# A change to a kernel

A Trainium2 kernel in raw Bass. Each change is traced through the code before it is run; then its result is given, and at the end why.

## The inputs

From the reference program:

~~~python
D_MODEL = 1024
BATCH = 1
SEQ = 1024
DEPTH = 2
EPS = 1e-6
PLE_DIM = 256
D_FF = 4 * D_MODEL
N_EVEN = (DEPTH + 1) // 2
N_ODD = DEPTH // 2
S5_WIDTH = D_MODEL // 2
S5_GROUP = 16
S5_GROUPS = S5_WIDTH // S5_GROUP
S5_STATE = 64
HG_WIDTH = D_MODEL // 2
HG_HEADS = 4
HG_DK = HG_WIDTH // HG_HEADS
HG_DV = HG_WIDTH // HG_HEADS
HG_CHUNK = 64
EVEN_IN = S5_WIDTH + 4 * HG_WIDTH
N_Q_HEADS = 16
N_KV_HEADS = 4
HEAD_DIM = D_MODEL // N_Q_HEADS
Q_PER_KV = N_Q_HEADS // N_KV_HEADS
WINDOW = 128
ATT_BLOCK = WINDOW
ODD_IN = (N_Q_HEADS + 2 * N_KV_HEADS) * HEAD_DIM
kernel_name = "hybrid_s5_hgrn2_swa_sink_trunk"
~~~

The reference program's inputs, by name, type and shape:

~~~text
x: float32 [1, 1024, 1024]
p: float32 [2, 1, 1024, 256]
mix_norm: float32 [2, 1024]
mlp_norm: float32 [2, 1024]
ple_norm: float32 [2, 1024]
final_norm: float32 [1024]
w_in_even: float32 [1, 1024, 2560]
w_out_even: float32 [1, 1024, 1024]
s5_lam_re: float32 [1, 32, 64]
s5_lam_im: float32 [1, 32, 64]
s5_log_dt: float32 [1, 32]
s5_b_re: float32 [1, 32, 64, 16]
s5_b_im: float32 [1, 32, 64, 16]
s5_c_re: float32 [1, 32, 16, 64]
s5_c_im: float32 [1, 32, 16, 64]
s5_d: float32 [1, 32, 16]
s5_w_glu: float32 [1, 512, 512]
s5_b_glu: float32 [1, 512]
hgrn_lb_logits: float32 [1, 512]
hgrn_norm: float32 [1, 4, 128]
w_qkv_odd: float32 [1, 1024, 1536]
w_o_odd: float32 [1, 1024, 1024]
attn_sinks: float32 [1, 16]
w_mlp_in: float32 [2, 1024, 4096]
w_mlp_out: float32 [2, 4096, 1024]
w_ple_up: float32 [2, 256, 1024]
w_ple_gate: float32 [2, 1024, 1024]
~~~

## The kernel

This version passes the check below. Parts that the changes do not touch are left out, as marked.

~~~python
from contextlib import ExitStack, contextmanager
import numpy as np
import concourse.bass as bass
from concourse import mybir
F32, F32R = mybir.dt.float32, mybir.dt.float32r
ALU, ACT = mybir.AluOpType, mybir.ActivationFunctionType
X = mybir.AxisListType.X
P = 128
D, T, FF, PLE = 1024, 1024, 4096, 256
KT = D // P
NB = T // P
HALF = 512
EPS = 1e-6
# ... lines 14 to 30 left out
ROW = dict(mix=0, mlp=16, ple=32, final=48, head_norm=56, b_glu=60, lb=64, d=68, lam_re=72, lam_im=88)
N_ROWS = 104
# ... lines 33 to 48 left out
def build(nc, a, out):
    ctx = ExitStack()
    base = 16512
    def at(name, shape, dt, offset):
        return nc.alloc_sbuf_tensor_at(name, shape, dt, offset=offset)
    K = 1024
    H_AT, XAH_AT, XAL_AT, XBH_AT, XBL_AT = (base + i * 32 * K for i in range(5))
    RAW_AT = base + 160 * K
    W_AT = RAW_AT + 8 * K
    MISC_AT = W_AT + 16 * K
    H = at("residual", [P, KT, T], F32, H_AT)
    XAh, XAl = at("x_hi", [P, KT, T], F32R, XAH_AT), at("x_lo", [P, KT, T], F32R, XAL_AT)
    XBh, XBl = at("mid_hi", [P, KT, T], F32R, XBH_AT), at("mid_lo", [P, KT, T], F32R, XBL_AT)
    RAW = at("w_raw", [P, 2, KT * P], F32, RAW_AT)
    WH, WL = at("w_hi", [P, 2, KT * P], F32R, W_AT), at("w_lo", [P, 2, KT * P], F32R, W_AT + 8 * K)
    RSTD = at("rstd", [P, T], F32, MISC_AT)
    ST = [at(f"stage{i}", [P, T], F32, MISC_AT + (1 + i) * 4 * K) for i in range(4)]
    SUMSQ, SQ = ST[3], ST[2]
    small_at = [MISC_AT + 20 * K]
    def small(name, shape):
        n = -(-int(np.prod(shape[1:])) * 4 // 32) * 32
        o = small_at[0]
        small_at[0] += n
        assert small_at[0] <= 229368, small_at[0]
        return at(name, shape, F32, o)
    ident, ones = small("identity", [P, P]), small("ones", [P, P])
    COLS = small("vectors", [P, N_ROWS])
    dist = small("distance", [P, 2 * P])
    sink, slope = small("sinks", [P, QH]), small("neg_slopes", [P, QH])
# ... lines 78 to 83 stand in the diff
    U = at("s5_u", [P, GROUPS, CH], F32, H_AT)
    TOEP = at("s5_toeplitz", [P, GROUPS, P], F32, H_AT + 16 * K)
    EW = at("s5_end_weights", [P, PAIRS, 2, P], F32, XBH_AT)
    YS = at("s5_y_chunks", [P, GROUPS, CH], F32, XBH_AT)
    BA = at("s5_ba", [P, 2, PAIRS, L, GRP], F32, XBH_AT + 16 * K)
    GK = at("s5_kernel", [GRP, GROUPS, P], F32, XBH_AT + 16 * K)
    CR = at("s5_state", [P, 2, PAIRS, CH], F32, XBH_AT + 16 * K)
    ROT = at("s5_rotation", [P, 2, PAIRS, CH], F32, XBL_AT)
    CA = at("s5_ca", [P, 2, PAIRS, L, GRP], F32, XBL_AT + 16 * K)
    CROW = at("s5_c_rows", [P, 2, 2, P], F32, XBL_AT)
    BRAW = at("s5_b", [P, 2, PAIRS, GRP], F32, XBL_AT + 2 * K)
    BB = at("s5_bbar", [P, 2, PAIRS, GRP], F32, XBL_AT + 4 * K)
    C0 = at("s5_c", [P, 2, PAIRS, GRP], F32, XBL_AT + 6 * K)
    PW = at("s5_powers", [P, 2, PAIRS, L + 1], F32, XBL_AT + 8 * K)
    PR = at("s5_params", [P, 28, PAIRS], F32, XBL_AT + 10 * K)
    PT1 = at("s5_tmp", [P, 1024], F32, XBL_AT + 12 * K)
    YT = at("s5_y", [P, 4, T], F32, H_AT)
    UT = at("s5_ut", [P, 4, T], F32, H_AT + 16 * K)
    XS = at("x_tokens", [P, NB, D], F32, XBH_AT)
    ROWS = at("vector_rows", [N_ROWS, P], F32, MISC_AT + 4 * K)
    hg = XAH_AT
    QV = at("hg_qv", [P, 2, 2, HALF], F32, hg)
    G = at("hg_g", [P, T], F32, hg + 8 * K)
    LVL = at("hg_levels", [P, 2, 7, HALF], F32, hg + 12 * K)
    KK = at("hg_k", [P, 2, HALF], F32, hg + 40 * K)
    QB = at("hg_q_decayed", [P, 2, HALF], F32, hg + 44 * K)
    KD = at("hg_k_decayed", [P, 2, HALF], F32, hg + 48 * K)
    OUTH = at("hg_out", [P, 2, HALF], F32, hg + 52 * K)
    F = at("hg_f", [P, HALF], F32, hg + 56 * K)
    BC = at("hg_cumulative", [P, HALF], F32, hg + 58 * K)
    TA = at("hg_tmp_a", [P, HALF], F32, hg + 60 * K)
    TB = at("hg_tmp_b", [P, HALF], F32, hg + 62 * K)
    TC = at("hg_tmp_c", [P, HALF], F32, H_AT + 0)
    TD = at("hg_tmp_d", [P, HALF], F32, H_AT + 2 * K)
    PA = at("hg_squares", [P, HALF], F32, H_AT + 4 * K)
    PD = at("hg_product", [P, HALF], F32, H_AT + 6 * K)
    PC = at("hg_gate", [P, T], F32, H_AT + 8 * K)
    ENDS = at("hg_chunk_decay", [P, 2, HALF // P], F32, H_AT + 12 * K)
# ... lines 122 to 127 left out
    AQ = at("at_q", [P, 2, 2, T], F32, XAH_AT)
    AK = at("at_k", [P, 2, T], F32, XAH_AT + 16 * K)
    AV = at("at_v", [HD, 2, T], F32, XAH_AT + 24 * K)
    AVT = at("at_v_tokens", [P, 2, NB, HD], F32, XAL_AT)
    BIAS = at("at_bias", [P, 2, 4, 2 * P], F32, XAL_AT + 4 * K)
    SC = at("at_scores", [P, RING, 4, 2 * P], F32, XAL_AT + 12 * K)
    PT = at("at_probs_t", [P, 2, 4, P], F32, XAL_AT + 28 * K)
# ... lines 135 to 141 stand in the diff
    u_dram = dram("u_dram", [S5W, T])
    y_dram = dram("y_dram", [S5W, T])
    fqig_dram = dram("fqig_dram", [HEADS * 4 * P, T])
    qkv_dram = dram("qkv_dram", [12 * P, T])
    with ctx:
        PS = ctx.enter_context(nc.psum_tensor("ps", [P, 8, HALF], F32))
# ... lines 148 to 152 left out
        names = """acc_done acc_free acc_free_act w_hi_done w_ready x_hi_done x_ready mid_hi_done mid_ready
        h_ready sq_done sq_used sumsq_ready ss_done ss_read rcp_done rstd_done relu_sq_done
# ... lines 155 to 157 left out
        s5_t_zeroed s5_t_loaded s5_u_loaded s5_end_done s5_end_read s5_states_ready s5_y_done s5_y_copied s5_y_stored
        s5_yt_loaded lb_in lb_exp glu_tanh_in glu_tanh glu_zz glu_sig masks_ready
        hg_f_loaded hg_g_loaded hg_f hg_sigmoid_f hg_log_f hg_k_made hg_cumulated hg_to_end hg_exp_b hg_exp_end hg_level hg_level_exp
        hg_qv_scaled hg_decayed hg_levels hg_g_scaled hg_sigmoid_g hg_gate_made
# ... lines 162 to 168 stand in the diff
        x_loaded = [sem(f"x_loaded{i}") for i in range(NB)]
        hg_qv_loaded = [sem(f"hg_qv_loaded{i}") for i in range(2)]
        at_loaded = [sem(f"at_loaded{i}") for i in range(2)]
        out_stored = [sem(f"out_stored{i}") for i in range(2)]
        def free_of(u):
            if 4 <= u < 20:
                return S["acc_free_act"], u - 3
            return S["acc_free"], (u + 1 if u < 4 else u - 15)
        block = ctx.enter_context(nc.Block())
        @block.sync
        def _(sp):
            def load(b, need, src):
                if need is not None:
                    sp.wait_ge(S["w_ready"], need)
                dst = RAW[:, b, :].rearrange("p (k n) -> p k n", n=src.shape[-1])
                sp.dma_start(dst, src).then_inc(w_loaded[b], 16)
            def cols(w, c):
                return w[:, c].rearrange("(k p) n -> p k n", p=P)
            def run(s0, n, w, c0=0):
                with sp.Fori(0, n // 2) as i:
                    for b in range(2):
                        load(b, i * 2 + (s0 + b - 1), cols(w, bass.ds(i * 2 * P + (c0 + b * P), P)))
            def mlp(s0, i):
                w_in, w_out = a["w_mlp_in"][i], a["w_mlp_out"][i]
                with sp.Fori(0, 4) as c:
# ... lines 194 to 205 left out
            for t in range(NB):
                sp.dma_start(XS[:, t, :], a["x"][0, t * P:(t + 1) * P, :]).then_inc(x_loaded[t], 16)
# ... lines 208 to 221 left out
            for b in range(2):
                sp.wait_ge(spilled[b], 16 * 10)
            sp.wait_ge(S["acc_done"], 20)
            def hg_load(dst, hd, j, cols_, signal):
                sp.dma_start(dst, fqig_dram[bass.ds(hd * 4 * P + j * P, P), cols_]).then_inc(signal, 16)
# ... lines 227 to 235 left out
            sp.wait_ge(S["hg_f"], 1)
            f_load(0, 1)
            with sp.Fori(1, HEADS) as hd:
                for half in range(2):
                    sp.wait_ge(S["hg_f"], hd * 2 + half)
                    f_load(hd, half)
                    sp.wait_ge(S["hg_lvl_done"], hd * NB + (half - 1) * NB // 2)
                    qv_load(hd, half)
                    if half == 0:
                        sp.wait_ge(S["hg_gate_made"], hd)
                        hg_load(G[:, :], hd, 3, slice(0, T), S["hg_g_loaded"])
            sp.wait_ge(S["hg_y_low"], 2 * HEADS)
            sp.wait_ge(S["h_spilled"], 16)
            sp.dma_start(H[:, :, :], h_dram.rearrange("(k p) t -> p k t", p=P)).then_inc(S["h_restored"], 16)
            with sp.Fori(1, 4) as i:
                for b in range(2):
                    load(b, i * 2 + (22 + b - 1), cols(w, bass.ds(i * 256 + b * P, P)))
# ... lines 253 to 257 left out
            for b in range(2):
                load(b, SLAB["wo"] + b - 1, cols(w, slice(b * P, (b + 1) * P)))
            for b in range(2):
                sp.wait_ge(spilled[b], 16 * 16)
            for g in range(KVH):
                par = g % 2
                if g >= 2:
                    sp.wait_ge(S["at_vt_done"], g - 1 + CREDIT)
                    sp.wait_ge(S["at_qk_done"], (g - 1) * NB + CREDIT)
                q = qkv_dram[g * 256:(g + 1) * 256, :].rearrange("(j p) t -> p j t", p=P)
                sp.dma_start(AQ[:, par, :, :], q).then_inc(at_loaded[par], 16)
                for r in range(2):
                    k = qkv_dram[1024 + g * HD:1024 + (g + 1) * HD, :]
                    sp.dma_start(AK[r * HD:(r + 1) * HD, par, :], k).then_inc(at_loaded[par], 16)
                sp.dma_start(AV[:, par, :], qkv_dram[1280 + g * HD:1280 + (g + 1) * HD, :]).then_inc(at_loaded[par], 16)
            with sp.Fori(1, 4) as i:
                for b in range(2):
                    load(b, i * 2 + (SLAB["wo"] + b - 1), cols(w, bass.ds(i * 256 + b * P, P)))
            mlp(SLAB["mlp1"], 1)
# ... lines 277 to 284 stand in the diff
        def _(pool):
            own = Own(pool, S["pool_step"])
            own(pool.memset(ident[:, :], 1.0))
            own(pool.affine_select(out=ident[:, :], in_=ident[:, :], compare_op=ALU.is_equal, fill=0.0,
                                   base=0, pattern=[[-1, P]], channel_multiplier=1))
            pool.memset(ones[:, :], 1.0).then_inc(S["consts_ready"], 1)
# ... lines 291 to 298 left out
            def split(b, s, visit, used):
                pool.wait_ge(w_loaded[b], visit)
                if used is not None:
                    pool.wait_ge(S["acc_done"], used)
                pool.nop().then_inc(S["pool_passed"], 1)
                pool.tensor_copy(WH[:, b, :], RAW[:, b, :]).then_inc(S["w_hi_done"], 1)
                pool.wait_ge(S["w_hi_done"], s)
                pool.tensor_tensor(WL[:, b, :], RAW[:, b, :], WH[:, b, :].bitcast(F32), ALU.subtract).then_inc(S["w_ready"], 1)
            def one(s, used):
                split(s % 2, s + 1, 16 * (s // 2 + 1), used)
# ... lines 309 to 355 left out
            def heads_chunks(hd, last):
# ... lines 357 to 359 left out
                pool.tensor_tensor(G[:, :], G[:, :], RSTD[:, :], ALU.mult).then_inc(S["hg_g_scaled"], 1)
# ... lines 361 to 404 left out
        def _(pe):
            for name in "hg_o_done at_vt_done at_qk_done at_pt_done".split():
                pe.nop().then_inc(S[name], CREDIT)
# ... lines 408 to 418 left out
            def one(s, u, x, **kw):
                pe.wait_ge(S["w_ready"], s + 1)
                if u >= 2:
                    pe.wait_ge(*free_of(u - 2))
                unit(ACC[u % 2], whs[s % 2], wls[s % 2], *x, **kw)
            def run(s0, u0, n, x):
                with pe.Fori(0, n // 2) as i:
                    for b in range(2):
                        pe.wait_ge(S["w_ready"], i * 2 + (s0 + b + 1))
                        pe.wait_ge(free_of(u0)[0], i * 2 + (free_of(u0)[1] + b - 2))
# ... lines 429 to 432 left out
            def sum_squares(n):
                pe.wait_ge(S["sumsq_ready"], n + 1)
                for h in range(2):
                    ins = pe.matmul(PS[:, 4 + h, :], ones[:, :], SUMSQ[:, h * HALF:(h + 1) * HALF], start=True, stop=True)
                ins.then_inc(S["ss_done"], 1)
# ... lines 438 to 444 left out
            pe.transpose(PS[:, 0, 0:N_ROWS], ROWS[:, :], ident[0:N_ROWS, 0:N_ROWS]).then_inc(S["cols_done"], 1)
# ... lines 446 to 463 left out
            pe.wait_ge(S["ss_read"], 1)
# ... lines 465 to 534 left out
            for s in range(2):
                pe.wait_ge(S["w_ready"], 21 + s)
                wh = WH[:, s, :].rearrange("p (k n) -> p k n", n=256)
                wl = WL[:, s, :].rearrange("p (k n) -> p k n", n=256)
                for j in range(2):
                    u = 20 + 2 * s + j
                    pe.wait_ge(*free_of(u - 2))
                    unit(ACC[j], wh[:, :, j * P:(j + 1) * P], wl[:, :, j * P:(j + 1) * P], XBh, XBl, kts=4, k0=4,
                         ready=(lambda k: (S["mid_ready"], k + 1)) if u == 20 else None)
            for u in (22, 23):
                pe.wait_ge(*free_of(u))
            pe.wait_ge(S["s5_y_copied"], 8)
            pe.wait_ge(S["masks_ready"], 1)
            def head(hd):
                for c in range(NB + 1):
                    half, t, b = c // 4, slice(c % 4 * P, (c % 4 + 1) * P), c % 2
                    if c < NB:
# ... lines 552 to 555 left out
                        pe.transpose(PS[:, 3, P:2 * P], KD[:, half, t], ident[:, :]).then_inc(S["hg_tr"], 1)
# ... lines 557 to 585 left out
                    if c in (4, 7):
                        pe.wait_ge(S["hg_squares_made"], hd * 2 + (c // 4 if c == 4 else 2))
                        pe.matmul(PS[:, 1, :], ones[:, :], PA[:, :], start=True, stop=True).then_inc(S["hg_ss"], 1)
# ... lines 589 to 595 left out
            def mlp(name, norm, mid0):
                s, u = SLAB[name], UNIT[name]
                first_two(s, u, norm)
                run(s + 2, u + 2, 6, XA)
                def down_two(c):
                    for b in range(2):
                        pe.wait_ge(S["w_ready"], c * 16 + (s + 8 + b + 1))
                        pe.wait_ge(S["acc_free"], c * 16 + (free_of(u + 8)[1] + b - 2))
                        ready = (lambda k: (S["mid_ready"], c * 8 + (mid0 + k + 1))) if b == 0 else None
                        unit(ACC[b], whs[b], wls[b], *XB, ready=ready)
                def two(off, x):
                    for b in range(2):
                        pe.wait_ge(S["w_ready"], off + (s + b + 1))
                        pe.wait_ge(S["acc_free"], off + (free_of(u)[1] + b - 2))
# ... lines 610 to 613 left out
                        two(c * 16 + m * 2 + 10, XB)
                    with pe.Fori(0, 4) as m:
                        two(c * 16 + m * 2 + 16, XA)
                for b in range(2):
# ... lines 618 to 623 stand in the diff
                pe.wait_ge(S["p_loaded"], 16 * (i + 1))
                pe.wait_ge(S["ss_read"], norm + 1)
                for k in range(2):
                    for t in range(NB):
                        ins = pe.transpose(PS[:, 4 + 2 * k + t // 4, (t % 4) * P:(t % 4 + 1) * P],
                                           PIN[:, t, k * P:(k + 1) * P], ident[:, :])
# ... lines 630 to 635 stand in the diff
                    wl = WL[:, n, :].rearrange("p (k n) -> p k n", n=HALF)
                    if n == 0:
                        pe.wait_ge(S["p_ready"], 2 * (i + 1))
                    for j in range(4):
                        v = u + 4 * n + j
                        pe.wait_ge(*free_of(v - 2))
                        unit(ACC[v % 2], wh[:, :, j * P:(j + 1) * P], wl[:, :, j * P:(j + 1) * P], PTh, PTl, kts=2)
            mlp("mlp0", 1, 8)
            embed(0, 2)
            first_two(SLAB["qkv"], UNIT["qkv"], 3)
            run(SLAB["qkv"] + 2, UNIT["qkv"] + 2, 10, XA)
            for u in (122, 123):
                pe.wait_ge(*free_of(u))
            pe.wait_ge(S["ss_read"], 4)
            with pe.Fori(0, KVH // 2) as gp:
                def after(name, i):
                    pe.wait_ge(S[name], gp * BODY + (max(i + 1, 0) + CREDIT))
                def v_tokens(i):
                    par = i // NB
                    pe.wait_ge(at_loaded[par], gp * 64 + 64)
                    after("at_o_done_lo", i - AHEAD - 2)
                    pe.nop().then_inc(S["pe_passed"], 1)
                    for n in range(NB):
                        ins = pe.transpose(PS[:, 3, n * HD:(n + 1) * HD], AV[:, par, n * P:(n + 1) * P], ident[0:HD, 0:HD])
# ... lines 660 to 670 left out
                def transposes(i):
                    pe.wait_ge(S["at_norm"], gp * BODY + (i + 1))
                    after("at_pt_copied", i - 1)
                    for h in ((1,) if i % NB == 0 else (0, 1)):
                        for j in range(4):
                            ins = pe.transpose(PS[:, h, j * P:(j + 1) * P], SC[:, i % RING, j, h * P:(h + 1) * P], ident[:, :])
                    ins.then_inc(S["at_pt_done"], 1)
                def outputs(i):
                    par, n, b = i // NB, i % NB, i % 2
                    after("at_pt_copied", i)
                    after("at_o_done_lo", i - 2)
# ... lines 682 to 696 left out
                        outputs(i - AHEAD)
            pe.wait_ge(S["at_o_done_lo"], KVH * NB + CREDIT)
            one(SLAB["wo"], UNIT["wo"], XB)
            one(SLAB["wo"] + 1, UNIT["wo"] + 1, XB)
# ... lines 701 to 719 stand in the diff
                act.nop().then_inc(S[name], CREDIT)
            own = Own(act, S["act_step"])
            def fn(o, i, f, **kw):
                return act.activation(o, i, f, **kw)
# ... lines 724 to 726 left out
            def settle():
                act.nop().then_inc(S["act_passed"], 1)
            def rows(name, n, src):
                act.dma_start(ROWS[ROW[name]:ROW[name] + n, :], src).then_inc(S["rows_loaded"], 16)
# ... lines 731 to 733 left out
            rows("final", 8, a["final_norm"].rearrange("(k p) -> k p", p=P))
# ... lines 735 to 747 left out
                        act.dma_start(CROW[:, h, r, two * STATES:(two + 1) * STATES],
                                      a[c][0].rearrange("(h q two) c p -> h two q c p", h=2, two=2)[h, two])\
                            .then_inc(S["s5_raw_loaded"], 16)
            for t in range(NB):
# ... lines 752 to 764 stand in the diff
                act.wait_ge(S["rcp_done"], n + 1)
                fn(RSTD[:, :], ST[1][:, :], ACT.Sqrt).then_inc(S["rstd_done"], 1)
            finish(0, "mix", 0)
            act.dma_start(h_dram.rearrange("(k p) t -> p k t", p=P), H[:, :, :]).then_inc(S["h_spilled"], 16)
            root(0)
            for u in range(4):
                act.wait_ge(S["acc_free"], u + 1)
                act.dma_start(u_dram[u * P:(u + 1) * P, :], ST[u % 2][:, :]).then_inc(spilled[u % 2], 16)
# ... lines 773 to 778 left out
            for two in range(2):
                half = slice(two * STATES, (two + 1) * STATES)
                own(fn(PR[half, 1, :], log_dt[half, two::2], ACT.Exp))
            act.nop().then_inc(S["s5_act"], 1)
            act.wait_ge(S["s5_dve"], 2)
            fn(p(3), p(2), ACT.Exp)
            fn(p(4), p(2), ACT.Exp, scale=float(L)).then_inc(S["s5_act"], 1)
            act.wait_ge(S["s5_dve"], 3)
            fn(p(6), p(5), ACT.Sin)
            fn(p(7), p(5), ACT.Sin, scale=0.5).then_inc(S["s5_act"], 1)
            def head_unit(u):
# ... lines 790 to 792 left out
                fn(ST[b][:, :], flat(ACC[b]), ACT.Copy).then_inc(S["acc_free_act"], 1)
                act.wait_ge(S["acc_free_act"], u - 3)
                act.dma_start(fqig_dram[(u - 4) * P:(u - 3) * P, :], ST[b][:, :]).then_inc(spilled[b], 16)
# ... lines 796 to 801 left out
            def four(n):
                g0 = 8 * (n // 2) + n % 2
# ... lines 804 to 836 left out
            for k in range(4):
                act.wait_ge(S["glu_tanh_in"], k + 1)
                fn(ST[3][:, :], ST[2][:, :], ACT.Tanh).then_inc(S["glu_tanh"], 1)
                act.wait_ge(S["glu_zz"], k + 1)
                fn(XBh[:, 4 + k, :].rearrange("p (c j) -> p j c", j=L), YT[:, k, :].rearrange("p (j c) -> p j c", j=L),
                   ACT.Copy, scale=0.5).then_inc(S["mid_hi_done"], 1)
                if k < 3:
                    head_unit(17 + k)
            for m in range(4):
# ... lines 846 to 848 left out
                fn(ST[2][:, :], flat(ACC[m % 2]), ACT.Sigmoid, bias=col("b_glu", m)).then_inc(S["glu_sig"], 1)
                act.wait_ge(S["glu_zz"], 5 + m)
                fn(XBh[:, m, :], ST[3][:, :], ACT.Copy).then_inc(S["mid_hi_done"], 1)
# ... lines 852 to 889 left out
            def head(hd, last):
                for c in range(NB + 1):
                    half, b = c // 4, c % 2
                    if c < NB:
                        act.wait_ge(S["hg_tr"], hd * NB + (c + 1))
                        fn(VT[:, b, :], PS[:, 3, 0:P], ACT.Copy)
                        fn(KDT[:, b, :], PS[:, 3, P:2 * P], ACT.Copy).then_inc(S["hg_tr_copied"], 1)
                    if c:
                        act.wait_ge(S["hg_o_done"], hd * NB + (c + CREDIT))
                        o = (c - 1) % 4 * P
                        fn(OUTH[:, (c - 1) // 4, o:o + P], PS[:, 1 - b, 0:P], ACT.Copy).then_inc(S["hg_o_copied"], 1)
# ... lines 901 to 927 left out
            finish(1, "mlp", 0)
            def hidden(u, m):
                act.wait_ge(S["acc_free"], u)
                own(fn(ST[1][:, :], ST[0][:, :], ACT.Square))
                settle()
                fn(XBh[:, bass.ds(m, 1), :].rearrange("p a t -> p (a t)"), ST[1][:, :], ACT.Copy).then_inc(S["mid_hi_done"], 1)
            def mlp(name, norm_after, gain, g0):
                f0 = free_of(UNIT[name])[1]
# ... lines 936 to 941 left out
                finish(norm_after, gain, g0)
            def embed(i, norm, nroot, after):
                u0 = UNIT[f"gate{i}"]
                act.wait_ge(S["acc_done"], u0)
                act.dma_start(PIN[:, :, :], a["p"][i, 0].rearrange("(t p) e -> p t e", p=P)).then_inc(S["p_loaded"], 16)
                root(nroot)
                for m in range(KT):
                    act.wait_ge(S["acc_free"], free_of(u0)[1] + m)
                    fn(GATE[:, m, :], ST[m % 2][:, :], ACT.Sigmoid).then_inc(S["gate_done"], 1)
                    if m in (2, 3):
# ... lines 952 to 958 stand in the diff
            for u in range(12):
                act.wait_ge(S["acc_free"], free_of(UNIT["qkv"])[1] + u)
                act.dma_start(qkv_dram[u * P:(u + 1) * P, :], ST[u % 2][:, :]).then_inc(spilled[u % 2], 16)
            with act.Fori(0, KVH // 2) as gp:
                def v_copy(par):
                    act.wait_ge(S["at_vt_done"], gp * 2 + (par + 1 + CREDIT))
                    fn(AVT[:, par, :, :].rearrange("p n d -> p (n d)"), PS[:, 3, :], ACT.Copy).then_inc(S["at_vt_copied"], 1)
# ... lines 966 to 971 left out
                def probs(i):
                    halves = slice(1, 2) if i % NB == 0 else slice(0, 2)
                    act.wait_ge(S["at_pt_done"], gp * BODY + (i + 1 + CREDIT))
                    fn(PT[:, halves, :, :].rearrange("p h j t -> p (h j t)"),
                       PS[:, halves, :].rearrange("p h t -> p (h t)"), ACT.Copy).then_inc(S["at_pt_copied"], 1)
                def out_high(i):
# ... lines 978 to 980 left out
                    fn(XBh[:, bass.ds(gp * 4 + 2 * (i // NB), 2), n * P:(n + 1) * P],
                       PS[:, 2 + i % 2, 0:256].rearrange("p (j t) -> p j t", t=P), ACT.Copy).then_inc(S["at_o_hi"], 1)
                for i in range(BODY + AHEAD + 1):
# ... lines 984 to 986 left out
                        v_copy(i // NB)
                    if AHEAD <= i < BODY + AHEAD:
                        probs(i - AHEAD)
                    if i < BODY:
# ... lines 991 to 1004 stand in the diff
                dve.nop().then_inc(S[name], CREDIT)
            own = Own(dve, S["dve_step"])
            tt = dve.tensor_tensor
            dve.wait_ge(S["cols_done"], 1)
            dve.tensor_copy(COLS[:, :], PS[:, 0, 0:N_ROWS]).then_inc(S["cols_ready"], 1)
            for t in range(NB):
                dve.wait_ge(S["x_tr_done"], 2 * t + 1)
                dve.tensor_copy(H[:, 0:4, t * P:(t + 1) * P], PS[:, 4 + (2 * t) % 4, :].rearrange("p (k t) -> p k t", t=P))\
# ... lines 1013 to 1016 left out
            for _ in range(8):
                dve.nop().then_inc(S["h_ready"], 1)
            def tile(buf, m):
                return buf[:, m, :] if isinstance(m, int) else buf[:, bass.ds(m, 1), :].rearrange("p a t -> p (a t)")
            def add_squares(norm, m):
                dve.wait_ge(S["sq_done"], m + (8 * norm + 1))
                tt(SUMSQ[:, :], SUMSQ[:, :], SQ[:, :], ALU.add).then_inc(S["sq_used"], 1)
                dve.wait_ge(S["sq_used"], m + (8 * norm + 1 + CREDIT))
            def low(norm, m, g):
                dve.wait_ge(S["x_hi_done"], m + (8 * norm + 1))
                dve.scalar_tensor_tensor(tile(XAl, m), tile(H, m), COLS[:, bass.ds(m + g, 1)], tile(XAh, m).bitcast(F32),
                                         ALU.mult, ALU.subtract).then_inc(S["x_ready"], 1)
                add_squares(norm, m)
            def start_norm():
                own(dve.memset(SUMSQ[:, :], 0.0))
            def end_norm():
                dve.nop().then_inc(S["sumsq_ready"], 1)
            def variance(norm):
                dve.wait_ge(S["ss_done"], norm + 1)
                dve.tensor_scalar(ST[0][:, :], flat(PS[:, 4:6, :]), 1.0 / D, EPS, ALU.mult, ALU.add).then_inc(S["ss_read"], 1)
                dve.wait_ge(S["ss_read"], norm + 1)
            def rstd(norm, n):
                variance(norm)
                dve.reciprocal(ST[1][:, :], ST[0][:, :]).then_inc(S["rcp_done"], 1)
                dve.wait_ge(S["rstd_done"], n + 1)
# ... lines 1042 to 1045 left out
            tt(floor_[:, :], x4, x4, ALU.subtract).then_inc(S["lb_in"], 1)
# ... lines 1047 to 1051 left out
            for u in range(4):
# ... lines 1053 to 1055 left out
                tt(ST[u % 2][:, :].rearrange("p (j c) -> p j c", j=L), flat(ACC[u % 2]).rearrange("p (c j) -> p j c", j=L),
                   RSTD[:, :].rearrange("p (c j) -> p j c", j=L), ALU.mult).then_inc(S["acc_free"], 1)
# ... lines 1058 to 1074 left out
            dve.nop().then_inc(S["s5_dve"], 1)
# ... lines 1076 to 1078 left out
            dve.nop().then_inc(S["s5_dve"], 1)
# ... lines 1080 to 1088 left out
            dve.nop().then_inc(S["s5_dve"], 1)
# ... lines 1090 to 1120 left out
            dve.nop().then_inc(S["s5_ba_ready"], 1)
# ... lines 1122 to 1134 left out
            dve.nop().then_inc(S["s5_ca_ready"], 1)
            dve.wait_ge(S["h_spilled"], 16)
            own(dve.memset(TOEP[:, :, :], 0.0))
            dve.nop().then_inc(S["s5_t_zeroed"], 1)
# ... lines 1139 to 1160 left out
            for half in range(2):
# ... lines 1162 to 1169 left out
                dve.nop().then_inc(S["s5_end_read"], 1)
# ... lines 1171 to 1184 left out
            dve.nop().then_inc(S["s5_states_ready"], 1)
# ... lines 1186 to 1192 left out
            for k in range(4):
# ... lines 1194 to 1198 left out
                tt(ST[2][:, :], ST[2][:, :], y, ALU.mult).then_inc(S["glu_tanh_in"], 1)
                dve.wait_ge(S["glu_tanh"], k + 1)
                dve.scalar_tensor_tensor(y, ST[3][:, :], 1.0, y, ALU.add, ALU.mult).then_inc(S["glu_zz"], 1)
# ... lines 1202 to 1205 left out
            for m in range(4):
                dve.wait_ge(S["glu_sig"], m + 1)
                dve.nop().then_inc(S["acc_free"], 1)
                dve.scalar_tensor_tensor(ST[3][:, :].rearrange("p (c j) -> p c j", j=L), YT[:, m, :].rearrange("p (j c) -> p c j", j=L),
                                         0.5, ST[2][:, :].rearrange("p (c j) -> p c j", j=L), ALU.mult, ALU.mult).then_inc(S["glu_zz"], 1)
                dve.wait_ge(S["mid_hi_done"], 5 + m)
                tt(XBl[:, m, :], ST[3][:, :], XBh[:, m, :].bitcast(F32), ALU.subtract).then_inc(S["mid_ready"], 1)
# ... lines 1213 to 1297 left out
            def residual(u0, norm, gain, factor):
                start_norm()
                with dve.Fori(0, KT // 2) as i:
                    for b in range(2):
# ... lines 1302 to 1304 left out
                        if factor is None:
                            tt(h, flat(ACC[b]), h, ALU.add).then_inc(S["acc_free"], 1)
                            dve.wait_ge(S["acc_free"], i * 2 + (free_of(u0)[1] + b))
                        else:
                            tt(ST[0][:, :], flat(ACC[b]), factor, ALU.mult).then_inc(S["acc_free"], 1)
                            dve.wait_ge(S["acc_free"], i * 2 + (free_of(u0)[1] + b))
                            tt(h, h, ST[0][:, :], ALU.add).then_inc(S["h_ready"], 1)
                        if factor is None:
                            dve.nop().then_inc(S["h_ready"], 1)
                        low(norm, m, ROW[gain[0]] + gain[1])
                end_norm()
            def mlp(name, norm, mid0, after):
                u0 = UNIT[name]
                f0 = free_of(u0)[1]
                def up(c):
                    with dve.Fori(0, 4) as i:
                        for b in range(2):
                            off = c * 16 + i * 2 + b
                            dve.wait_ge(S["acc_done"], off + (u0 + 1))
                            dve.tensor_scalar(ST[0][:, :], flat(ACC[b]), 0.0, None, ALU.max).then_inc(S["acc_free"], 1)
                            dve.wait_ge(S["mid_hi_done"], c * 8 + i * 2 + (mid0 + b + 1))
                            tt(tile(XBl, i * 2 + b), ST[1][:, :], tile(XBh, i * 2 + b).bitcast(F32), ALU.subtract).then_inc(S["mid_ready"], 1)
                def down(c):
                    base_ = own.n
                    with dve.Fori(0, 4) as i:
                        for b in range(2):
                            off = c * 16 + i * 2 + b
                            dve.wait_ge(S["acc_done"], off + (u0 + 9))
                            tt(ST[0][:, :], flat(ACC[b]), RSTD[:, :], ALU.mult).then_inc(S["acc_free"], 1)
                            dve.wait_ge(S["acc_free"], off + (f0 + 8))
                            h = tile(H, i * 2 + b)
                            own.n = c * 8 + i * 2 + (start + b)
                            own(tt(h, h, ST[0][:, :], ALU.add))
                with dve.Fori(0, 4) as i:
                    for b in range(2):
                        dve.wait_ge(S["acc_done"], i * 2 + (u0 + b + 1))
                        dve.tensor_scalar(ST[0][:, :], flat(ACC[b]), 0.0, None, ALU.max).then_inc(S["acc_free"], 1)
                        dve.wait_ge(S["mid_hi_done"], i * 2 + (mid0 + b + 1))
                        tt(tile(XBl, i * 2 + b), ST[1][:, :], tile(XBh, i * 2 + b).bitcast(F32), ALU.subtract).then_inc(S["mid_ready"], 1)
                dve.wait_ge(S["mid_ready"], mid0 + 8)
                rstd_squared(norm)
                start = own.n
                with dve.Fori(0, 3) as c:
                    down(c)
# ... lines 1349 to 1355 stand in the diff
                    dve.wait_ge(S["acc_done"], u0 + m + 1)
                    if m >= 2:
                        dve.wait_ge(S["gate_done"], 8 * i + m - 1)
                    tt(ST[m % 2][:, :], flat(ACC[m % 2]), RSTD[:, :], ALU.mult).then_inc(S["acc_free"], 1)
                    dve.wait_ge(S["acc_free"], free_of(u0)[1] + m)
                    if m in (2, 3):
                        k = m - 2
# ... lines 1363 to 1368 stand in the diff
                    dve.wait_ge(S["acc_done"], u0 + m + 1)
# ... lines 1370 to 1379 stand in the diff
            mlp("mlp0", 1, 8, (2, ("ple", 0)))
            embed(0, 2, 1, 3, ("mix", 8))
            rstd(3, 2)
            for u in range(12):
                dve.wait_ge(S["acc_done"], UNIT["qkv"] + u + 1)
                dve.wait_ge(spilled[u % 2], 16 * (10 + u // 2))
                tt(ST[u % 2][:, :], flat(ACC[u % 2]), RSTD[:, :], ALU.mult).then_inc(S["acc_free"], 1)
# ... lines 1387 to 1389 left out
            with own.loop(KVH // 2, AT_STEPS) as gp:
                def bias(par):
                    dve.wait_ge(at_loaded[par], gp * 64 + 64)
                    for s, j in enumerate((0, 2, 1, 3)):
                        own(dve.tensor_scalar(BIAS[:, par, s, :], dist[:, :], slope[:, bass.ds(gp * 8 + (4 * par + j), 1)], None, ALU.mult))
                def score(i):
# ... lines 1396 to 1401 left out
                    dve.scalar_tensor_tensor(sc, ps, HD ** -0.5, BIAS[:, par, :, lo:], ALU.mult, ALU.add).then_inc(S["at_scored"], 1)
                    dve.wait_ge(S["at_scored"], gp * BODY + (i + 1 + CREDIT))
                    own(dve.tensor_reduce(sm[:, 0, s, :], sc, X, ALU.max))
                    sk = sink[:, bass.ds(gp * 8 + 4 * par, 4)].rearrange("p (j r) -> p r j", r=2)
                    mx, ex = (sm[:, k, s, :].rearrange("p (r j) -> p r j", r=2) for k in (0, 3))
                    own(tt(mx, mx, sk, ALU.max))
                    own(tt(ex, sk, mx, ALU.subtract))
                    dve.tensor_scalar(sm[:, 0, s, :], sm[:, 0, s, :], -1.0, None, ALU.mult).then_inc(S["at_max"], 1)
                def denominators(i):
                    s = i % RING
                    dve.wait_ge(S["at_exp"], gp * BODY + (i + 1))
                    own(tt(sm[:, 2, s, :], sm[:, 1, s, :], sm[:, 3, s, :], ALU.add))
                    dve.reciprocal(sm[:, 2, s, :], sm[:, 2, s, :]).then_inc(S["at_den"], 1)
                def out_low(i):
                    n = i % NB
                    dve.wait_ge(S["at_o_hi"], gp * BODY + (i + 1))
                    t, heads = slice(n * P, (n + 1) * P), bass.ds(gp * 4 + 2 * (i // NB), 2)
                    tt(XBl[:, heads, t], PS[:, 2 + i % 2, 0:256].rearrange("p (j t) -> p j t", t=P),
                       XBh[:, heads, t].bitcast(F32), ALU.subtract).then_inc(S["at_o_done_lo"], 1)
                for i in range(BODY + AHEAD + 1):
# ... lines 1422 to 1424 left out
                        score(i)
                    if 1 <= i <= BODY:
                        denominators(i - 1)
                    if i > AHEAD:
# ... lines 1429 to 1438 stand in the diff
    s5_log_dt=(1, GROUPS), s5_b_re=(1, GROUPS, STATES, GRP), s5_b_im=(1, GROUPS, STATES, GRP),
    s5_c_re=(1, GROUPS, GRP, STATES), s5_c_im=(1, GROUPS, GRP, STATES), s5_d=(1, GROUPS, GRP),
    s5_w_glu=(1, S5W, S5W), s5_b_glu=(1, S5W), hgrn_lb_logits=(1, S5W), hgrn_norm=(1, HEADS, P),
    w_qkv_odd=(1, D, 12 * P), w_o_odd=(1, D, D), attn_sinks=(1, QH), w_mlp_in=(2, D, FF), w_mlp_out=(2, FF, D),
    w_ple_up=(2, PLE, D), w_ple_gate=(2, D, D))
def kernel(**inputs):
# ... lines 1445 to 1449 left out
    out = nc.dram_tensor("out", (1, T, D), F32, kind="ExternalOutput").ap()
    build(nc, a, out)
    return run_bass_kernel_spmd(nc, [arrays], core_ids=[0]).results[0]["out"]
~~~

## The check

Each version is built for the chip and then run in the instruction-level simulator with its race detector on. The run must end, and the outputs must be finite and agree with the reference within bounds. A version can fail by a data race, a semaphore race, a deadlock, NaN or inf, wrong values, a read of memory that it has not written, or a refusal by the build. The simulator fills memory that was never written with NaN and refuses most reads of bytes that still belong to an earlier tile. The race detector takes semaphore waits and drains, with what follows from them, as order. Queue order serves between TensorE's matmuls and transposes, except in the row-tile case below; on another engine it does not order a compute instruction's write after an earlier compute instruction's read, whatever the distance. It also counts as data races, when nothing orders them, two engines on one PSUM bank and 32-partition quadrant, reads included; two matmuls from different row tiles of one tiling mode into one bank and quadrant; and two Pool instructions in which different Q7 cores both read or both write the same 16 partitions, the cores being counted from each operand's start partition. A wait on an engine's compute instruction covers its earlier compute instructions. Most reads of SBUF or PSUM bytes last written under another tensor's name are refused, padding included.

## Change 1, to the kernel above

~~~diff
--- before.py
+++ after.py
@@ -78,6 +78,7 @@
     log_dt = small("s5_log_dt", [P, GROUPS])
     keep, floor_ = small("one_minus_lb", [P, HEADS]), small("lb_floor", [P, HEADS])
     sm = small("softmax_stats", [P, 4, RING, 4])
+    root_mean = small("final_rstd", [P, 2, NB // 2])
     phase = small("s5_phase", [P, 6, PAIRS])
     def col(name, i):
         return COLS[:, ROW[name] + i:ROW[name] + i + 1]
@@ -135,7 +136,8 @@
     PTh, PTl = at("p_hi", [P, 2, T], F32R, XBH_AT), at("p_lo", [P, 2, T], F32R, XBH_AT + 8 * K)
     PIN = at("p_tokens", [P, NB, PLE], F32, XBH_AT + 16 * K)
     GATE = at("gate", [P, KT, T], F32, XBL_AT)
-    OT = at("out_tokens", [P, 2, D], F32, XBL_AT)
+    OT = at("out_tokens", [P, NB, D], F32, XAH_AT)
+    HG = at("residual_gain", [P, KT, T], F32, XAL_AT)
     def dram(name, shape):
         return nc.dram_tensor(name, shape, F32, kind="Internal").ap()
     h_dram = dram("residual_dram", [D, T])
@@ -162,7 +164,9 @@
         hg_tr hg_tr_copied hg_lvl_done hg_lvl_read hg_att hg_ds_done hg_state hg_o_done hg_o_copied
         hg_squares_made hg_ss hg_ss_read hg_rstd hg_y_ready hg_y_high hg_y_low dist_ready slopes_ready
         at_vt_done at_vt_copied at_qk_done at_scored at_max at_exp at_den at_norm at_pt_done at_pt_copied at_o_done at_o_hi at_o_done_lo
-        p_loaded p_tr p_hi p_ready gate_done fin_ready fin_tr fin_copied""".split()
+        p_loaded p_tr p_hi p_ready gate_done
+        last_done last_free last_h last_sq last_sq_used last_gain last_tr last_copied last_ss last_var last_root
+        scaled_dve scaled_act""".split()
         S = {n: sem(n) for n in names}
         w_loaded = [sem(f"w_loaded{i}") for i in range(2)]
         spilled = [sem(f"spilled{i}") for i in range(2)]
@@ -277,8 +281,8 @@
             run(SLAB["gate1"], 8, a["w_ple_gate"][1])
             ple_up(SLAB["up1"], 1)
             for n in range(NB):
-                sp.wait_ge(S["fin_copied"], n + 1)
-                sp.dma_start(out[0, n * P:(n + 1) * P, :], OT[:, n % 2, :]).then_inc(out_stored[n % 2], 16)
+                sp.wait_ge(S[("scaled_dve", "scaled_act")[n % 2]], n // 2 + 1)
+                sp.dma_start(out[0, n * P:(n + 1) * P, :], OT[:, n, :]).then_inc(out_stored[n % 2], 16)
             for b in range(2):
                 sp.wait_ge(out_stored[b], 16 * NB // 2)
         @block.gpsimd
@@ -618,6 +622,45 @@
                     ready = (lambda k: (S["mid_ready"], mid0 + 24 + k + 1)) if b == 0 else None
                     one(s + 56 + b, u + 56 + b, XB, ready=ready)
                 run(s + 58, u + 58, 6, XB)
+            def last_embed(s):
+                pe.wait_ge(S["w_ready"], s + 2)
+                pe.wait_ge(S["p_ready"], 4)
+                pe.wait_ge(S["p_hi"], 4)
+                for v in (202, 203):
+                    pe.wait_ge(*free_of(v))
+                def transposes(e):
+                    half, m = e // KT, e % KT
+                    pe.wait_ge(S["last_gain"], e + 1)
+                    if e >= 3:
+                        pe.wait_ge(S["last_copied"], e - 2)
+                    for j in range(4):
+                        n = 4 * half + j
+                        ins = pe.transpose(PS[:, 4 + e % 3, j * P:(j + 1) * P], HG[:, m, n * P:(n + 1) * P], ident[:, :])
+                    ins.then_inc(S["last_tr"], 1)
+                def sum_of_tokens(half):
+                    pe.wait_ge(S["last_sq_used"], KT * (half + 1))
+                    for j in range(4):
+                        n = 4 * half + j
+                        ins = pe.matmul(PS[:, 7, n * 4:(n + 1) * 4], SUMSQ[:, n * P:(n + 1) * P], ones[:, 0:4], start=True, stop=True)
+                    ins.then_inc(S["last_ss"], 1)
+                for e in range(2 * KT):
+                    half, m = e // KT, e % KT
+                    if e >= 4:
+                        pe.wait_ge(S["last_free"], e - 3)
+                    ws = [w[:, m // 4, :].rearrange("p (k n) -> p k n", n=HALF)[:, :, m % 4 * P:(m % 4 + 1) * P] for w in (WH, WL)]
+                    t = slice(half * HALF, (half + 1) * HALF)
+                    for k in range(2):
+                        for w, x in ((ws[0], PTh), (ws[0], PTl), (ws[1], PTh)):
+                            ins = pe.matmul(PS[:, e % 4, :], w[:, k, :], x[:, k, t],
+                                            start=(k == 0 and w is ws[0] and x is PTh), stop=(k == 1 and w is ws[1]))
+                    ins.then_inc(S["last_done"], 1)
+                    if e >= 2:
+                        transposes(e - 2)
+                    if e == KT + 2:
+                        sum_of_tokens(0)
+                for e in (14, 15):
+                    transposes(e)
+                sum_of_tokens(1)
             def embed(i, norm):
                 s, u = SLAB[f"gate{i}"], UNIT[f"gate{i}"]
                 first_two(s, u, norm)
@@ -630,6 +673,8 @@
                     ins.then_inc(S["p_tr"], 1)
                 run(s + 2, u + 2, 6, XA)
                 s, u = SLAB[f"up{i}"], UNIT[f"up{i}"]
+                if i == 1:
+                    return last_embed(s)
                 for n in range(2):
                     pe.wait_ge(S["w_ready"], s + n + 1)
                     wh = WH[:, n, :].rearrange("p (k n) -> p k n", n=HALF)
@@ -701,19 +746,6 @@
             run(SLAB["wo"] + 2, UNIT["wo"] + 2, 6, XB)
             mlp("mlp1", 4, 40)
             embed(1, 5)
-            sum_squares(6)
-            pe.wait_ge(S["ss_read"], 7)
-            for u in (210, 211):
-                pe.wait_ge(*free_of(u))
-            pe.wait_ge(S["fin_ready"], 8)
-            for n in range(NB):
-                for h in range(2):
-                    e = 2 * n + h
-                    if e >= 4:
-                        pe.wait_ge(S["fin_copied"], n - 1)
-                    for j in range(4):
-                        ins = pe.transpose(PS[:, 4 + e % 4, j * P:(j + 1) * P], H[:, 4 * h + j, n * P:(n + 1) * P], ident[:, :])
-                    ins.then_inc(S["fin_tr"], 1)
         @block.scalar
         def _(act):
             for name in "hg_tr_copied hg_o_copied at_pt_copied".split():
@@ -752,13 +784,12 @@
                 act.wait_ge(S["x_tr_done"], 2 * t + 2)
                 fn(H[:, 4:8, t * P:(t + 1) * P], PS[:, 4 + (2 * t + 1) % 4, :].rearrange("p (k t) -> p k t", t=P), ACT.Copy)\
                     .then_inc(S["x_tr_act"], 1)
-            def finish(norm, gain, g0, split=True):
+            def finish(norm, gain, g0):
                 with act.Fori(0, KT) as m:
                     hm = H[:, bass.ds(m, 1), :].rearrange("p a t -> p (a t)")
                     wait("h_ready", m + (8 * norm + 1))
-                    if split:
-                        fn(XAh[:, bass.ds(m, 1), :].rearrange("p a t -> p (a t)"), hm, ACT.Identity,
-                           scale=COLS[:, bass.ds(m + (ROW[gain] + g0), 1)]).then_inc(S["x_hi_done"], 1)
+                    fn(XAh[:, bass.ds(m, 1), :].rearrange("p a t -> p (a t)"), hm, ACT.Identity,
+                       scale=COLS[:, bass.ds(m + (ROW[gain] + g0), 1)]).then_inc(S["x_hi_done"], 1)
                     wait("sq_used", m + 8 * norm + CREDIT)
                     fn(SQ[:, :], hm, ACT.Square).then_inc(S["sq_done"], 1)
             def root(n):
@@ -952,7 +983,8 @@
                         k = m - 2
                         act.wait_ge(S["p_tr"], 2 * i + k + 1)
                         fn(PTh[:, k, :], flat(PS[:, 4 + 2 * k:6 + 2 * k, :]), ACT.Copy).then_inc(S["p_hi"], 1)
-                finish(*after)
+                if after:
+                    finish(*after)
             mlp("mlp0", 2, "ple", 0)
             embed(0, 2, 1, (3, "mix", 8))
             root(2)
@@ -991,14 +1023,30 @@
                         exps(i)
             finish(4, "mlp", 8)
             mlp("mlp1", 5, "ple", 8)
-            embed(1, 5, 3, (6, "final", 0, False))
-            root(4)
-            for n in range(NB):
-                act.wait_ge(S["fin_tr"], 2 * n + 2)
-                if n >= 2:
-                    act.wait_ge(out_stored[n % 2], 16 * (n // 2))
-                own(fn(OT[:, n % 2, :], PS[:, 4 + (2 * n) % 4:6 + (2 * n) % 4, :].rearrange("p a b -> p (a b)"), ACT.Copy))
-                act.nop().then_inc(S["fin_copied"], 1)
+            embed(1, 5, 3, None)
+            for e in range(2 * KT + 3):
+                if e < 2 * KT:
+                    half, m = e // KT, e % KT
+                    t = slice(half * HALF, (half + 1) * HALF)
+                    act.wait_ge(S["last_h"], e + 1)
+                    if e >= 2:
+                        act.wait_ge(S["last_sq_used"], e - 1)
+                    fn(SQ[:, e % 2 * HALF:(e % 2 + 1) * HALF], H[:, m, t], ACT.Square).then_inc(S["last_sq"], 1)
+                    fn(HG[:, m, t], H[:, m, t], ACT.Identity, scale=col("final", m)).then_inc(S["last_gain"], 1)
+                if e >= 3:
+                    half, m = (e - 3) // KT, (e - 3) % KT
+                    act.wait_ge(S["last_tr"], e - 2)
+                    fn(OT[:, 4 * half:4 * half + 4, m * P:(m + 1) * P], PS[:, 4 + (e - 3) % 3, :].rearrange("p (n f) -> p n f", f=P), ACT.Copy)\
+                        .then_inc(S["last_copied"], 1)
+                for half in range(2):
+                    if e == (KT + 4, 2 * KT + 2)[half]:
+                        act.wait_ge(S["last_var"], half + 1)
+                        fn(root_mean[:, half, :], root_mean[:, half, :], ACT.Sqrt).then_inc(S["last_root"], 1)
+                        act.wait_ge(S["last_root"], half + 1)
+                        act.wait_ge(S["last_copied"], KT * (half + 1))
+                        for j in (1, 3):
+                            o = OT[:, 4 * half + j, :]
+                            fn(o, o, ACT.Identity, scale=root_mean[:, half, j:j + 1]).then_inc(S["scaled_act"], 1)
         @block.vector
         def _(dve):
             for name in "hg_lvl_read hg_state hg_ss_read at_o_done_lo at_scored sq_used".split():
@@ -1349,7 +1397,7 @@
                     up(c + 1)
                 own.n = start + 24
                 residual(u0 + 56, *after, RSTD[:, :])
-            def embed(i, norm, nroot, after, gain, last=False):
+            def embed(i, norm, nroot, after, gain):
                 u0 = UNIT[f"gate{i}"]
                 rstd(norm, nroot)
                 for m in range(KT):
@@ -1363,6 +1411,8 @@
                         dve.wait_ge(S["p_hi"], 2 * i + k + 1)
                         tt(PTl[:, k, :], flat(PS[:, 4 + 2 * k:6 + 2 * k, :]), PTh[:, k, :].bitcast(F32), ALU.subtract).then_inc(S["p_ready"], 1)
                 dve.wait_ge(S["gate_done"], 8 * i + 8)
+                if i == 1:
+                    return
                 u0 = UNIT[f"up{i}"]
                 start_norm()
                 for m in range(KT):
@@ -1370,10 +1420,7 @@
                     tt(ST[0][:, :], flat(ACC[m % 2]), GATE[:, m, :], ALU.mult).then_inc(S["acc_free"], 1)
                     dve.wait_ge(S["acc_free"], free_of(u0)[1] + m)
                     tt(H[:, m, :], H[:, m, :], ST[0][:, :], ALU.add).then_inc(S["h_ready"], 1)
-                    if last:
-                        add_squares(after, m)
-                    else:
-                        low(after, m, ROW[gain[0]] + gain[1])
+                    low(after, m, ROW[gain[0]] + gain[1])
                 end_norm()
             dve.wait_ge(S["h_restored"], 16)
             residual(UNIT["out"], 1, ("mlp", 0), None)
@@ -1429,10 +1476,39 @@
                         out_low(i - AHEAD - 1)
             residual(UNIT["wo"], 4, ("mlp", 8), None)
             mlp("mlp1", 4, 40, (5, ("ple", 8)))
-            embed(1, 5, 3, 6, None, last=True)
-            rstd(6, 4)
-            for m in range(KT):
-                dve.scalar_tensor_tensor(H[:, m, :], H[:, m, :], col("final", m), RSTD[:, :], ALU.mult, ALU.mult).then_inc(S["fin_ready"], 1)
+            embed(1, 5, 3, None, None)
+            start_norm()
+            def sum_squares(e):
+                half = e // KT
+                t = slice(half * HALF, (half + 1) * HALF)
+                dve.wait_ge(S["last_sq"], e + 1)
+                if e >= 1:
+                    dve.wait_ge(S["last_sq_used"], e)
+                tt(SUMSQ[:, t], SUMSQ[:, t], SQ[:, e % 2 * HALF:(e % 2 + 1) * HALF], ALU.add).then_inc(S["last_sq_used"], 1)
+            def scale(half):
+                rm = root_mean[:, half, :]
+                dve.wait_ge(S["last_ss"], half + 1)
+                own(dve.tensor_scalar(rm, PS[:, 7, half * 16:(half + 1) * 16:4], 1.0 / D, EPS, ALU.mult, ALU.add))
+                dve.reciprocal(rm, rm).then_inc(S["last_var"], 1)
+                dve.wait_ge(S["last_root"], half + 1)
+                dve.wait_ge(S["last_copied"], KT * (half + 1))
+                for j in (0, 2):
+                    o = OT[:, 4 * half + j, :]
+                    dve.tensor_scalar(o, o, rm[:, j:j + 1], None, ALU.mult).then_inc(S["scaled_dve"], 1)
+            for e in range(2 * KT):
+                half, m = e // KT, e % KT
+                t = slice(half * HALF, (half + 1) * HALF)
+                part = ST[0][:, e % 2 * HALF:(e % 2 + 1) * HALF]
+                dve.wait_ge(S["last_done"], e + 1)
+                tt(part, PS[:, e % 4, :], GATE[:, m, t], ALU.mult).then_inc(S["last_free"], 1)
+                dve.wait_ge(S["last_free"], e + 1)
+                tt(H[:, m, t], H[:, m, t], part, ALU.add).then_inc(S["last_h"], 1)
+                if e:
+                    sum_squares(e - 1)
+                if e == KT + 4:
+                    scale(0)
+            sum_squares(2 * KT - 1)
+            scale(1)
 _SHAPES = dict(
     x=(1, T, D), p=(2, 1, T, PLE), mix_norm=(2, D), mlp_norm=(2, D), ple_norm=(2, D), final_norm=(D,),
     w_in_even=(1, D, 5 * S5W), w_out_even=(1, D, D), s5_lam_re=(1, GROUPS, STATES), s5_lam_im=(1, GROUPS, STATES),
~~~

### Trace

1. The hunks in order.
- Smalls: `root_mean` [P,2,4] added.
- Maps: `OT` becomes [P,8,1024] at XAH_AT; new `HG` [P,8,1024] at XAL_AT.
- Semaphores: three `fin_*` names leave, thirteen names arrive.
- SP: stores wait on `scaled_dve` or `scaled_act`, one `OT` slot per block.
- PE: `last_embed` replaces the last up projection, norm sum and final transposes. Banks 0-3 hold products, 4-6 transposes, 7 token sums.
- ACT: `finish` loses `split`, `embed` may skip it, and a new 19-trip tail is added.
- DVE: `embed` returns early for i == 1; a tail with `sum_squares` and `scale` is added.

2. Space. MISC_AT is 16512 + 184·1024 = 204928, so smalls start at 225408. `SC` spans 16 KiB, which gives RING = 4. Bytes: 512+512+416+1024+64+64+128+32+32+256+32+384 = 3456, ending at 228864 under 229368. Any other small tensors in omitted lines cannot be counted. `OT` and `HG` are each 32 KiB, exactly their regions.

3. Do the product banks clash with the gate units? PE waits `free_of(202)` and `free_of(203)`, `acc_free` 187 and 188, the last two gate evacuations. For e = 4, `last_free` >= 1 covers the DVE read of bank 0; for e = 15, >= 12 covers e = 11, bank 3.

4. Weights and arithmetic. `w_ready` >= s+2 covers both slabs; m = 5 reads slab 1, columns 128-255, matching the old j loop. The terms are hi·hi, hi·lo, lo·hi for two k. `start` holds only at the first and `stop` only at the sixth. `p_ready` 4 and `p_hi` 4 cover PTl and PTh, and also free banks 4-7 of the token transposes. `up1` is the last slab, so the lost `acc_done` increments have no printed waiter.

5. Transposes. `transposes(0)` waits `last_gain` 1, bank 4. `transposes(3)` reuses bank 4 after `last_copied` 1. `transposes(15)` waits 13, the copy of 12 from that same bank. It reads `HG[:, 7, 512:1024]`, written by ACT trips 8-15 per m; each block lies in the half just written. ACT copies e-3 after `last_tr` e-2. Bank by bank the counts agree.

6. Is `HG` written over `XAl` while PE still reads it? ACT waits `last_h` 1, which follows `last_done` 1, which follows all gate matmuls on PE. `OT` over `XAh` is written after `last_tr` 1, with the same chain. DVE's older readers of `XAh` lie before its `last_h` increment. Both names are written before being read.

7. DVE reuses `part` = half of `ST[0]`. Queue order does not protect its write after a read. At e = 2, the read by the H addition of e = 0 must be done. In trip 1, `sum_squares(0)` waits `last_sq` 1, which ACT gives only after `last_h` 1. At e = 15, trip 14 waited `last_sq` 14, so `last_h` 14 holds, the addition of e = 13. At e = 0 and 1, `gate_done` 16 covers ACT's reads of the gate stages. `last_free` e+1 orders the addition's read of `part`.

8. `SQ` halves. ACT at e = 2 waits `last_sq_used` 1, the reader of half 0; at e = 15 it waits 14, the reader of e = 13. The first two trips follow DVE's earlier reads through `last_h`. `SUMSQ` is cleared through `own`, after `variance(5)` had seen PE's `ss_done`. Each addition waits for the preceding one (`last_sq_used` >= e), so the accumulation has no unguarded read.

9. Token sums. `sum_of_tokens(0)` at PE trip 10 waits `last_sq_used` 8 and reads tokens 0-511; DVE's later additions touch 512-1023. Output is [128 tokens, 4] at columns 4n. The PSUM page of the Trainium skill says a start flag clears bits of the bank but not its data, so four single matmuls keep their columns. DVE reads `0:16:4`, four values matching `rm`, j giving n = 4·half + j.
Could PE's second writes hit bank 7 during DVE's first read? They wait `last_sq_used` 16, incremented after `scale(0)`'s instructions on DVE, and a wait covers earlier ones.

10. The root. DVE's `own` tensor_scalar completes before `reciprocal`; `last_var` hands `rm` to ACT; `Sqrt` increments `last_root`, which both consumers await. The result is (sum/D + EPS)^(-1/2), per token partition, while the gain was applied per feature in `HG`. The factor order gives the same final norm.

11. Can the three queues lock? DVE trip 12 enters `scale(0)` after giving `last_h` 13. It needs `last_ss` 1 (PE trip 10, fed by `sum_squares(7)` in DVE trip 8) and `last_root` 1. ACT trip 12 needs `last_h` 13, `last_sq_used` 11 (DVE trip 11), and `last_tr` 10. The latter is from PE trip 11, which needs `last_free` 8 and `last_gain` 10. All precede the block. Then `last_var` comes without needing later ACT work, and `last_copied` 8 came in ACT trip 10.
At the end, PE's `transposes(15)` needs `last_copied` 13 (ACT trip 15), then `sum_of_tokens(1)` needs 16 squares. ACT trip 18 copies entry 15 and meets `last_var` 2; `range(19)` includes it. No cycle appears.

12. Scaling and storing. After `last_copied` 8 or 16, DVE takes j = 0, 2 and ACT j = 1, 3, disjoint rows of `OT`; ACT also waits on its own copies. ACT's half 1 copies do not touch half 0. SP's n = 6 waits `scaled_dve` 4, n = 7 `scaled_act` 4; n = 2 and 3 wait 2. The DMA page warns about intermediate counts of a shared semaphore; here only the full total 64 per semaphore is awaited, four stores each. Each new semaphore has one incrementing engine.

13. Operands: fp32 matmuls with N = 4, fp32 transposes of 128 by 128 into fp32 banks, per-partition scales [P,1], and ACT/DVE on PSUM are legal. No Pool or DMA touches PSUM. DVE reads banks 0-3 and 7, ACT 4-6, so no shared bank in the tail.

14. Weighing. No fault was followed to a failure. The riskiest new access is DVE's rewrite of the `ST[0]` half two trips after its read, closed by `dve.wait_ge(S["last_sq"], e + 1)` in `sum_squares` through ACT's `last_h` wait. Next is the reuse of bank 7, closed by `last_sq_used` 16. Uncertainty rests on any unseen small tensors and on `Own`. The forecast is a pass.

Verdict before the run: it passes the check (chance of passing: 88 in 100).

### Result

The version passed the check.

## Why change 1 passed

A near version failed with a data race:

~~~text
RaceCondition: Single-core race (core 0)
READ(stage3_61) without proper synchronization with prior op WRITE(stage3_61) which is DVE instruction #1434, but this READ is only synchronized with DVE instructions through #1433.
Prior Instruction I-10619 : DVE TensorTensor wait:S[last_sq_used]>=7 out=[dt.float32@stage3_61_set:[[1024, 128], [1, 512]]] in=[dt.float32@stage3_61_set:[[1024, 128], [1, 512]], dt.float32@stage2_60_set+512:[[1024, 128], [1, 512]]] op=AluOpType.add  update:S[last_sq_used]++1
[cut]
~~~

From that version to this one:

~~~diff
--- before.py
+++ after.py
@@ -166,5 +166,5 @@
         at_vt_done at_vt_copied at_qk_done at_scored at_max at_exp at_den at_norm at_pt_done at_pt_copied at_o_done at_o_hi at_o_done_lo
         p_loaded p_tr p_hi p_ready gate_done
-        last_done last_free last_h last_sq last_sq_used last_gain last_tr last_copied last_sumsq last_ss last_var last_root
+        last_done last_free last_h last_sq last_sq_used last_gain last_tr last_copied last_ss last_var last_root
         scaled_dve scaled_act""".split()
         S = {n: sem(n) for n in names}
@@ -639,5 +639,5 @@
                     ins.then_inc(S["last_tr"], 1)
                 def sum_of_tokens(half):
-                    pe.wait_ge(S["last_sumsq"], half + 1)
+                    pe.wait_ge(S["last_sq_used"], KT * (half + 1))
                     for j in range(4):
                         n = 4 * half + j
@@ -1486,6 +1486,4 @@
                     dve.wait_ge(S["last_sq_used"], e)
                 tt(SUMSQ[:, t], SUMSQ[:, t], SQ[:, e % 2 * HALF:(e % 2 + 1) * HALF], ALU.add).then_inc(S["last_sq_used"], 1)
-                if e % KT == KT - 1:
-                    dve.nop().then_inc(S["last_sumsq"], 1)
             def scale(half):
                 rm = root_mean[:, half, :]
~~~

The easiest place to break is the handover of `SUMSQ` from DVE to PE. `sum_of_tokens` now waits `pe.wait_ge(S["last_sq_used"], KT * (half + 1))`. That semaphore is raised by the addition itself, `.then_inc(S["last_sq_used"], 1)`, so 8 means the eighth addition (e = 7) has completed, and 16 the sixteenth.

The near version waited on `last_sumsq`, raised by `dve.nop()` placed after that addition with no wait between. The message's prior write is the DVE add waiting `last_sq_used>=7`, which is e = 7, the last addition of half 0. The read of `stage3` (`SUMSQ`) is covered only through #1433, while the write is #1434. The message does not print the reader; it is likely the first matmul of `sum_of_tokens(0)`.

The deciding rule comes from the Trainium skill's PSUM page: an increment on a trailing nop is no completion signal, and the increment belongs on the producing instruction. The message applies it here. `end_norm` also uses a nop, but `add_squares` first waits on `sq_used` for its last addition.

Other reuses hold by their own counts: `last_free` for banks 0-3, `last_copied` for banks 4-6, `last_sq` through `last_h` for the halves of `ST[0]`, and `last_sq_used` for the halves of `SQ`.

On a chip. No chip run of this version is shown, and a pass in the simulator leaves that open.

The trace in hindsight. The forecast was right. Step 9 decided it: PE waits `last_sq_used` 8 before reading tokens 0-511, and 16 before the second half. It did not spell out that the increment sits on the addition rather than on a nop, and step 14 ranked `ST[0]` and bank 7 above this handover.

Step 2 leaves open whether omitted lines hold other small tensors, and step 11 reasons about deadlock by hand; the pass settles both, and step 14's doubt about `Own`, for the simulator. Step 4's remark on `acc_done` rested on printed waiters only.

To carry over. When a change hands a buffer from one engine to another, check that the awaited increment sits on the last writing instruction or on a later compute instruction of that engine, or that a nop carrying it comes after a wait for that write or an explicit drain.
